# A change to a kernel

A Trainium2 kernel in Tile. Each change is traced through the code before it is run; then its result is given, and at the end why.

## The inputs

From the reference program:

~~~python
D_MODEL = 1024
BATCH = 1
SEQ = 512
DEPTH = 1
N_MEM = 256
BLOCK = 128
FOX_HEADS = 8
FOX_HD = 64
SWA_HEADS = 8
SWA_KV_HEADS = 2
SWA_HD = 64
WINDOW = 128
MEM_HEADS = 4
MEM_HD = 128
N_BRANCH = 3
PEER_HEADS = 8
N_KEYS = 128
N_EXPERTS = N_KEYS * N_KEYS
PEER_QD = 256
PEER_TOPK = 16
PEER_CHUNK = 128
EPS = 1e-6
NEG_INF = -1e30
FOX_W = FOX_HEADS * FOX_HD
SWA_W = SWA_HEADS * SWA_HD
SWA_KV_W = SWA_KV_HEADS * SWA_HD
MEM_W = MEM_HEADS * MEM_HD
IN_WIDTHS = (FOX_W, FOX_W, FOX_W, FOX_HEADS, SWA_W, SWA_KV_W, SWA_KV_W, MEM_W, N_BRANCH * D_MODEL)
IN_COLS = 3 * FOX_W + FOX_HEADS + SWA_W + 2 * SWA_KV_W + MEM_W + N_BRANCH * D_MODEL
kernel_name = 'hybrid_fox_swa_mem_peer_block'
_drawn_inputs = setup_inputs
def setup_inputs(seed: int = 0) -> dict:
    key = jax.random.key(seed)
    ks = jax.random.split(key, 25)
    L = DEPTH
    D = D_MODEL
    def nrm(k, shape, scale):
        return scale * jax.random.normal(k, shape, jnp.float32)
    return {
        'x': nrm(ks[0], (BATCH, SEQ, D), 1.0),
        'mem': nrm(ks[1], (BATCH, N_MEM, D), 1.0),
        'norm1_g': 1.0 + nrm(ks[2], (L, D), 0.02),
        'w_in': nrm(ks[3], (L, D, IN_COLS), D ** -0.5),
        'b_gate': nrm(ks[4], (L, N_BRANCH * D), 0.02),
        'b_forget': 2.0 + nrm(ks[5], (L, FOX_HEADS), 0.5),
        'fox_q_g': 1.0 + nrm(ks[6], (L, FOX_HD), 0.02),
        'fox_k_g': 1.0 + nrm(ks[7], (L, FOX_HD), 0.02),
        'swa_q_g': 1.0 + nrm(ks[8], (L, SWA_HD), 0.02),
        'swa_k_g': 1.0 + nrm(ks[9], (L, SWA_HD), 0.02),
        'swa_sinks': nrm(ks[10], (L, SWA_HEADS), 0.5),
        'mem_norm_g': 1.0 + nrm(ks[11], (L, D), 0.02),
        'w_mem_kv': nrm(ks[12], (L, D, 2 * MEM_W), D ** -0.5),
        'mem_q_g': 1.0 + nrm(ks[13], (L, MEM_HD), 0.02),
        'mem_k_g': 1.0 + nrm(ks[14], (L, MEM_HD), 0.02),
        'w_fox_o': nrm(ks[15], (L, FOX_W, D), FOX_W ** -0.5),
        'w_swa_o': nrm(ks[16], (L, SWA_W, D), SWA_W ** -0.5),
        'w_mem_o': nrm(ks[17], (L, MEM_W, D), MEM_W ** -0.5),
        'w_out': nrm(ks[18], (L, D, D), D ** -0.5),
        'norm2_g': 1.0 + nrm(ks[19], (L, D), 0.02),
        'w_peer_q': nrm(ks[20], (L, D, PEER_HEADS * PEER_QD), D ** -0.5),
        'peer_keys1': nrm(ks[21], (L, PEER_HEADS, N_KEYS, PEER_QD // 2), (PEER_QD // 2) ** -0.5),
        'peer_keys2': nrm(ks[22], (L, PEER_HEADS, N_KEYS, PEER_QD // 2), (PEER_QD // 2) ** -0.5),
        'peer_u': nrm(ks[23], (L, N_EXPERTS, D), D ** -0.5),
        'peer_v': nrm(ks[24], (L, N_EXPERTS, D), (PEER_HEADS * PEER_TOPK) ** -0.5),
    }
def setup_inputs(seed=0):
    import zlib
    import numpy as np
    out = dict(_drawn_inputs(seed))
    spreads = {}
    factors = {'norm1_g': 6.286,
     'b_gate': 8.0,
     'fox_q_g': 8.0,
     'fox_k_g': 8.0,
     'swa_q_g': 8.0,
     'swa_k_g': 8.0,
     'swa_sinks': 105.589,
     'mem_norm_g': 8.0,
     'mem_q_g': 8.0,
     'mem_k_g': 8.0,
     'norm2_g': 47.834}
    for name, (base, spread) in spreads.items():
        noise = np.random.default_rng([zlib.crc32(name.encode()), seed]).standard_normal(out[name].shape)
        drawn = base * np.exp(spread * noise) if base else spread * noise
        out[name] = jnp.asarray(drawn.astype(out[name].dtype))
    for name, factor in factors.items():
        out[name] = (out[name] * factor).astype(out[name].dtype)
    return out
~~~

## The kernel

This version passes the check below. Parts that the changes do not touch are left out, as marked.

~~~python
from contextlib import ExitStack
import concourse.bass as bass
import concourse.tile as tile
from concourse import mybir
from concourse._compat import with_exitstack
F32 = mybir.dt.float32
F32R = mybir.dt.float32r
BF16 = mybir.dt.bfloat16
I32 = mybir.dt.int32
U32 = mybir.dt.uint32
AF = mybir.ActivationFunctionType
OP = mybir.AluOpType
AX = mybir.AxisListType
S, D, NB, KC = 512, 1024, 4, 8
NMEM = 256
EPS = 1e-6
TOPK = 16
PH = 8
NK = 128
NJ = PH * TOPK
NC = 64
GROUPS = ((0,), (1, 2, 3))
BIG = 3
DENSE = (2, 3)
ND = len(DENSE)
TD = 128 * ND
FIRST_U, COVER, DURING, AFTER = 8, 24, 25, 0
KEPT = FIRST_U + COVER
SPILT = (128 - KEPT) // 2
AMONG, UNWEIGHED = 1.0, 14
LAG = FIRST_U + COVER + DURING + AFTER
GA_LATE = 6
URING = 6
VFAR = 3
PLAIN_ROWS, V_EARLY = 12, 5
GQ_AT, GQ_PARTS = 1, 4
RAW_MORE = 5
STEPS_U = 4
SPARE, STEPS_N = 4, 0.8
AHD = 3
GSPLIT = 4
GT = 4
TG = 16
GK = 8
WSLOT = 4 * 264
AHEAD, ROWS_IN, MORE = 4, 5, 2
LATER = 400
PACE = {"search": 9.0, "choose": 8.0, "rows": 3.5}
EARLY_ROWS, PER_ROW = 176, 4.6
@with_exitstack
def tile_block(ctx: ExitStack, tc: tile.TileContext, t: dict, out: bass.AP):
    nc = tc.nc
    V, A, PE, G = nc.vector, nc.scalar, nc.tensor, nc.gpsimd
    consts = ctx.enter_context(tc.tile_pool(name="consts", bufs=1))
    big = ctx.enter_context(tc.tile_pool(name="big", bufs=1))
    small = ctx.enter_context(tc.tile_pool(name="small", bufs=4))
    psum = ctx.enter_context(tc.tile_pool(name="psum", bufs=2, space=bass.MemoryType.PSUM))
    dram = ctx.enter_context(tc.tile_pool(name="dram", bufs=1, space=bass.MemoryType.DRAM))
    wp = ctx.enter_context(tc.tile_pool(name="wp", bufs=3))
    ep = ctx.enter_context(tc.tile_pool(name="ep", bufs=1, side="right"))
    BANKS = {"mm": 2, "tg": 1, "tp": 2, "sc": 2, "acc": 1}
    def bank(tag):
        return psum.tile([128, 512], F32, tag=tag, name=tag, bufs=BANKS[tag])
    side, credit, inside, pace = [iter(())], [0.0], [False], ["search"]
    def pump(part=1.0):
        if inside[0]:
            return
        inside[0] = True
        credit[0] += part * PACE[pace[0]]
        while credit[0] > 0:
            if pace[0] == "search":
                cost = next(side[0], None)
            else:
                with tc.high_priority(-LATER):
                    cost = next(side[0], None)
            if cost is None:
                credit[0] = 0.0
                break
            credit[0] -= cost
        inside[0] = False
    due, share = [0.0], [0.0]
    early, loads = [], [0]
    def load_raw(src, n):
        loads[0] += 1
        pool = early[0] if early and loads[0] % (RAW_MORE + 3) >= 3 else wp
        raw = pool.tile([128, WSLOT], F32, tag="raw", name="raw")
        fill(raw, src, n)
        return raw
    def fill(raw, src, n):
        if len(src.shape) == 3:
            nc.sync.dma_start(raw[:, :n].rearrange("p (c w) -> p c w", c=src.shape[0]), src.rearrange("c p w -> p c w"))
        else:
            nc.sync.dma_start(raw[:, :n], src)
    def load(src, n, w, fetch=None):
        pump()
        raw = (fetch or load_raw)(src, n * w)
        hi = wp.tile([128, WSLOT], F32R, tag="whi", name="whi")
        A.copy(hi[:, :n * w], raw[:, :n * w])
        return raw[:, :n * w], hi[:, :n * w], n, src.shape[0] if len(src.shape) == 3 else 1
    def rest(loaded, pool):
        raw, hi, n, c = loaded
        w = raw.shape[1]
        lo = wp.tile([128, WSLOT], F32R, tag="wlo", name="wlo")[:, :w]
        due[0] += pool
        if due[0] >= 1.0:
            due[0] -= 1.0
            G.tensor_tensor(lo, raw, hi.bitcast(F32), op=OP.subtract)
        else:
            V.tensor_sub(lo, raw, hi.bitcast(F32))
        if c > 1:
            return [x.rearrange("p (c n w) -> p n c w", c=c, n=n) for x in (hi, lo)]
        return [x.rearrange("p (n w) -> p n w", n=n) for x in (hi, lo)]
    def load_split(src, n, w, pool=None, fetch=None):
        return rest(load(src, n, w, fetch), share[0] if pool is None else pool)
    def split(hi, lo, src):
        A.copy(hi, src)
        V.tensor_sub(lo, src, hi.bitcast(F32))
    def mm3(ps, l, r, first=True, last=True):
        (lh, ll), (rh, rl) = l, r
        PE.matmul(ps, lh, rh, start=first, stop=False)
        PE.matmul(ps, lh, rl, start=False, stop=False)
        PE.matmul(ps, ll, rh, start=False, stop=last)
    def small_f(n, tag, bufs=None):
        return small.tile([128, n], F32, tag=tag, name=tag, **({"bufs": bufs} if bufs else {}))
    def wide(tag, nb, dt=F32):
        slot = big.tile([128, (1 if tag == "mg0" else BIG) * D], dt, tag=tag, name=tag)
        return slot[:, :nb * D]
    def by_token(x):
        return x.rearrange("p (b d) -> p b d", d=D)
    def by_k(x):
        return x.rearrange("p (k s) -> p k s", k=KC)
    def chunks(x):
        return [x[:, k] for k in range(x.shape[1])]
    def pair(nb):
        return [by_k(wide(tag, nb, F32R)) for tag in ("hhi", "hlo")]
    xg = by_token(wide("mg0", 1))
    cst = consts.tile([128, 5, 128], F32, name="cst")
    for hf in range(2):
# ... lines 139 to 141 left out
    gcol = consts.tile([128, 46], F32, name="gcol")
    nc.sync.dma_start(gcol, t["g_cols"])
    g1, g2, gm = gcol[:, 0:8], gcol[:, 8:16], gcol[:, 16:24]
    g_fq, g_fk, g_sq, g_sk, g_mq, g_mk = (gcol[:, 24 + i:25 + i] for i in range(6))
    eps = consts.tile([128, 24], F32, name="eps")
    V.memset(eps, EPS)
    mhalf = consts.tile([128, 24], F32, name="mhalf")
    V.memset(mhalf, -0.5)
    def rsqrt_mean(ss, n, size):
        v = small.tile([128, 24], F32, tag="rsv", name="rsv")[:, :n]
        y = small.tile([128, 24], F32, tag="rsy", name="rsy")[:, :n]
        V.scalar_tensor_tensor(v, ss, 1.0 / size, eps[:, :n], op0=OP.mult, op1=OP.add)
        G.tensor_tensor(y, v, mhalf[:, :n], op=OP.pow)
        return y
    def squares(x, dst):
        junk = big.tile([128, D], BF16, tag="junk", name="junk")
        A.activation(junk[:, :x.shape[1]], x, AF.Square, accum_out=dst)
    def new_sums(parts):
        return small.tile([128, BIG, 4], F32, tag="sums", name="sums", bufs=2)[:, :, :parts]
    def factors(sums, nb):
        ss = small_f(BIG, "rss", 2)[:, :nb]
        V.reduce_sum(ss, sums[:, :nb], axis=AX.X)
        return rsqrt_mean(ss, nb, D)
    def diagonals(r, nb):
        dg = small.tile([128, BIG, 128], F32, tag="dg", name="dg", bufs=1)
        for b in range(nb):
            A.activation(dg[:, b], ident, AF.Copy, scale=r[:, b:b + 1])
        return dg
    def turn(xs, g, hi, lo, dg=None, tags=("tp", "sc")):
        w = 128 * len(xs)
        for dc in range(KC):
            ps = bank(tags[dc % len(tags)])
            for b, x in enumerate(xs):
                dst, src = ps[:, b * 128:(b + 1) * 128], x[:, dc * 128:(dc + 1) * 128]
                if dg is None:
                    PE.transpose(dst, src, ident)
                else:
                    PE.matmul(dst, src, dg[:, b], start=True, stop=True)
            A.activation(hi[dc], ps[:, :w], AF.Copy, scale=g[:, dc:dc + 1])
            if lo:
                V.scalar_tensor_tensor(lo[dc], ps[:, :w], g[:, dc:dc + 1], hi[dc].bitcast(F32),
                                       op0=OP.mult, op1=OP.subtract)
    def norm_t(xs, sums, g, hi, lo, tags=("tp", "sc")):
        turn(xs, g, hi, lo, diagonals(factors(sums, len(xs)), len(xs)), tags)
    xsum = new_sums(2)
    for hf in range(2):
        squares(xg[:, 0, hf * 512:(hf + 1) * 512], xsum[:, 0, hf:hf + 1])
    first_w = [load_raw(t["w_skvf"][half], 4 * 264) for half in range(2)]
    nc.sync.dma_start(cst[:, 1:], t["c_mats"][:, 1:])
    pre = ExitStack()
    pp = pre.enter_context(tc.tile_pool(name="pp", bufs=2))
    hT = [chunks(by_k(x)) for x in (ep.tile([128, D], F32R, tag="own", name="own"),
                                    pp.tile([128, D], F32R, name="ownlo", bufs=1))]
    norm_t([xg[:, 0]], xsum, g1, *hT)
    identb = consts.tile([128, 128], BF16, name="identb")
    V.tensor_copy(identb, ident)
    hb = consts.tile([128, 24], F32, name="hb")
    nc.sync.dma_start(hb, t["b_gate_cols"])
    hbh = consts.tile([128, 24], F32, name="hbh")
# ... lines 201 to 204 left out
    grow = consts.tile([128, 16], F32, name="grow")
    rows = t["g_rows"]
    nc.sync.dma_start(grow, bass.AP(tensor=rows.tensor, offset=rows.offset, ap=[[0, 128], [1, 16]]))
    b_forget, sinks = grow[:, 0:8], grow[:, 8:16]
    causb = consts.tile([128, 128], BF16, name="causb")
    V.tensor_copy(causb, caus)
    nsink = consts.tile([128, 8], F32, name="nsink")
    V.tensor_scalar(nsink, sinks, -1.0, None, op0=OP.mult)
    distb = pp.tile([128, 256], BF16, name="distb", bufs=1)
    slope = pp.tile([128, 8, 128], BF16, name="slope", bufs=1)
    raw = wp.tile([128, WSLOT], F32, tag="raw", name="raw")
    nc.sync.dma_start(raw[:, :256], t["c_dist"])
    V.tensor_copy(distb, raw[:, :256])
    for h in range(8):
        A.mul(slope[:, h], ident, 2.0 ** -(h + 1))
    def gemm_nat(lhs, src, n, nb, use, more=None, fetch=None):
        w = [load_split(src[half], 4, n, fetch=fetch) for half in range(2)]
        for b in range(nb):
            ps = bank("mm")[:, :n]
            tok = slice(b * 128, (b + 1) * 128)
            for dc in range(KC):
                wh, wl = (x[:, dc % 4] for x in w[dc // 4])
                mm3(ps, (lhs[0][dc][:, tok], lhs[1][dc][:, tok]), (wh, wl), dc == 0, dc == KC - 1 and not more)
            if more:
                PE.matmul(ps, ones, more, start=False, stop=True)
            use(b, ps)
    def gemm_plain(lhs, src, n, use, fetch):
        ps = bank("mm")[:, :n]
        for half in range(2):
            pump()
            raw = fetch(src[half], 4 * n)
            if len(src[half].shape) == 3:
                w = raw[:, :4 * n].rearrange("p (c k w) -> p k c w", c=src[half].shape[0], k=4)
            else:
                w = raw[:, :4 * n].rearrange("p (k w) -> p k w", k=4)
            for k in range(4):
                dc = 4 * half + k
                PE.matmul(ps, lhs[dc], w[:, k], start=dc == 0, stop=dc == KC - 1)
        use(0, ps)
    def halves(two):
        return two[:, :, :512], two[:, :, 512:]
    def gemm_tr(h, src):
        w = load_split(src, 8, 128)
        ps = bank("mm")[:, :h[0][0].shape[1]]
        for dc in range(KC):
            mm3(ps, (w[0][:, dc], w[1][:, dc]), (h[0][dc], h[1][dc]), dc == 0, dc == KC - 1)
        return ps
    def heads(lhs, src, nb, nh, hd, pad=0, n=None, also=None, fetch=None):
        z = pp.tile([128, BIG, 4 * 66], F32, tag="qn", name="qn")
        z = z[:, :nb, :nh * (hd + pad)].rearrange("p b (h d) -> p b h d", h=nh)
        ss = small_f(BIG * 4, "hss")[:, :nb * nh]
        def use(b, ps):
            A.copy(z[:, b, :, :hd], ps[:, :nh * hd].rearrange("p (h d) -> p h d", h=nh))
            sq = pp.tile([128, 256], F32, tag="sq", name="sq")[:, :nh * hd]
            A.square(sq, ps[:, :nh * hd])
            V.reduce_sum(ss[:, b * nh:b * nh + nh], sq.rearrange("p (h d) -> p h d", h=nh), axis=AX.X)
            if also:
                also(b, ps)
        gemm_nat(lhs, src, n or nh * hd, nb, use, fetch=fetch)
        r = rsqrt_mean(ss, nb * nh, hd)
        for b in range(nb):
            if nb < BIG:
                V.tensor_mul(z[:, b, :, :hd], z[:, b, :, :hd],
                             r[:, b * nh:b * nh + nh, None].to_broadcast([128, nh, hd]))
                continue
            for h in range(nh):
                A.activation(z[:, b, h, :hd], z[:, b, h, :hd], AF.Copy, scale=r[:, b * nh + h:b * nh + h + 1])
        return z
    def tr_heads(dst, qn, g, pieces):
        nb = qn.shape[1]
        w = 128 * nb
        per = 512 // w
        for n, i0 in enumerate(range(0, len(pieces), per)):
            ps = bank(("tg", "tp")[n % 2])
            some = pieces[i0:i0 + per]
            k = some[0](0).shape[1]
            for i, f in enumerate(some):
                for b in range(nb):
                    PE.transpose(ps[:k, i * w + b * 128:i * w + (b + 1) * 128], f(b), ident)
            A.activation(dst[:k, i0:i0 + len(some)], ps[:k, :len(some) * w].rearrange("p (i s) -> p i s", s=w),
                         AF.Copy, scale=g[:k])
    def p_t(p, tiles):
        ps = bank("tp")
        for i in range(tiles):
            PE.transpose(ps[:, i * 128:(i + 1) * 128], p[:, i * 128:(i + 1) * 128], ident)
        pT = pp.tile([128, 512], F32, tag="pT", name="pT")
        A.copy(pT[:, :tiles * 128], ps[:, :tiles * 128])
        return pT
    def new_p():
        return pp.tile([128, 512], F32, tag="p", name="p")
    def new_oT(g):
        return tuple(pp.tile([128, 4, BIG * 128], F32R, tag=n, name=n, bufs=1)[:, :, :128 * len(GROUPS[g])]
                     for n in ("ohi", "olo"))
    def finish(oT, po, den, nh, hd, i0, lb):
        w = nh * hd
        V.reciprocal(den, den)
        o = pp.tile([128, 512], F32, tag="o", name="o", bufs=1)
        V.tensor_mul(o[:, :w].rearrange("p (h d) -> p h d", h=nh), po[:, :w].rearrange("p (h d) -> p h d", h=nh),
                     den[:, :, None].to_broadcast([128, nh, hd]))
        ps = bank("tp")
        for i in range(w // 128):
            PE.transpose(ps[:, i * 128:(i + 1) * 128], o[:, i * 128:(i + 1) * 128], ident)
        dst = slice(i0, i0 + w // 128), slice(lb * 128, (lb + 1) * 128)
        split(oT[0][:, dst[0], dst[1]], oT[1][:, dst[0], dst[1]], ps[:, :w].rearrange("p (u t) -> p u t", t=128))
    sv = pp.tile([128, NB, 128], F32, name="sv", bufs=1)
    skT = pp.tile([128, 1, S], F32, name="skT", bufs=1)
    xf = consts.tile([128, NB, 8], F32, name="xf")
    cum = consts.tile([128, NB, 8], F32, name="cum")
    def skvf(g, hT):
        bl = GROUPS[g]
        nb = len(bl)
        bs = slice(bl[0], bl[0] + nb)
        def also(b, ps):
            A.copy(sv[:, bl[b]], ps[:, 128:256])
            V.tensor_add(xf[:, bl[b]], ps[:, 256:264], b_forget)
        skn = heads(hT, t["w_skvf"], nb, 2, 64, n=264, also=also, fetch=(lambda src, n: first_w.pop(0)) if g == 0 else None)
        tr_heads(skT[:, :, bl[0] * 128:(bl[0] + nb) * 128], skn, g_sk,
                 [lambda b: skn[:, b].rearrange("p h d -> p (h d)")])
        ab = small.tile([128, BIG, 8], F32, tag="ab", name="ab", bufs=2)[:, :nb]
        A.activation(ab, xf[:, bs], AF.Abs)
        A.activation(ab, ab, AF.Exp, scale=-1.0)
        A.activation(ab, ab, AF.Ln, bias=1.0)
        V.scalar_tensor_tensor(xf[:, bs], xf[:, bs], 0.0, ab, op0=OP.min, op1=OP.subtract)
        ps = bank("tg")
        for i, b in enumerate(bl):
            for j in range(b):
                PE.matmul(ps[:, i * 8:i * 8 + 8], ones, xf[:, j], start=j == 0, stop=False)
            PE.matmul(ps[:, i * 8:i * 8 + 8], tri, xf[:, b], start=b == 0, stop=True)
        V.tensor_copy(cum[:, bs].rearrange("p b h -> p (b h)"), ps[:, :nb * 8])
    def memory():
        mx = by_token(wide("mg1", 2))
        for b in range(2):
            nc.sync.dma_start(mx[:, b], t["mem"][b * 128:(b + 1) * 128])
        mT = [chunks(big.tile([128, BIG * D], F32R, tag=tag, name="mT")[:, :KC * NMEM].rearrange(
# ... lines 339 to 348 left out
    mkT = pp.tile([128, 4, NMEM], F32, name="mkT", bufs=1)
    mv = pp.tile([128, 2, 512], F32, name="mv", bufs=1)
    fkT, fv = {}, {}
    def new_q(g):
        return pp.tile([128, 4, BIG * 128], F32, tag="qT", name="qT", bufs=1)[:, :, :128 * len(GROUPS[g])]
    def fox_qkv(g, c, hT):
# ... lines 355 to 357 left out
        if g == 0:
            fkT[c] = pp.tile([128, 4, S], F32, tag="kT", name="kT")
            fv[c] = pp.tile([128, NB, 256], F32, tag="v", name="v")
# ... lines 361 to 390 left out
    def window_q(g, hT):
        qT = new_q(g)
        qs = [heads(hT, t["w_nat"][6 + c], len(GROUPS[g]), 4, 64) for c in range(2)]
        for c, qn in enumerate(qs):
            tr_heads(qT[:, 2 * c:2 * c + 2], qn, g_sq,
                     [lambda b, i=i: qn[:, b, 2 * i:2 * i + 2, :].rearrange("p h d -> p (h d)") for i in range(2)])
        return qT
# ... lines 398 to 427 left out
    def memory_q(g, hT):
        qT = new_q(g)
        qs = [heads(hT, t["w_nat"][8 + c], len(GROUPS[g]), 2, 128) for c in range(2)]
        for c, qn in enumerate(qs):
            tr_heads(qT[:, 2 * c:2 * c + 2], qn, g_mq, [lambda b, h=h: qn[:, b, h, :] for h in range(2)])
        return qT
# ... lines 434 to 454 left out
    def new_g(w):
        return pp.tile([128, BIG * 128], F32, tag="g", name="g", bufs=KC)[:, :w]
    def gates(g, i, hT, ccs=range(4)):
        gs = []
        for cc in ccs:
            c0 = 8 * i + 2 * cc
            if len(GROUPS[g]) == 1:
                bias = pp.tile([128, 256], F32, tag="sq", name="bias")
# ... lines 463 to 474 left out
        def gated(dst, g, ps):
            if i == 0:
                V.scalar_tensor_tensor(dst, g, 1.0, ps, op0=OP.add, op1=OP.mult)
            else:
                V.scalar_tensor_tensor(g, g, 1.0, ps, op0=OP.add, op1=OP.mult)
                V.tensor_add(dst, dst, g)
# ... lines 481 to 495 left out
    def mixers(g, hT):
# ... lines 497 to 520 left out
        mT = [by_k(ep.tile([128, D], F32, tag="own", name="own"))] if nb == 1 else pair(nb)
        if nb == 1:
            for q in range(2):
                ps = bank("tp")
                for i in range(4):
                    PE.transpose(ps[:, i * 128:(i + 1) * 128], merged[:, (4 * q + i) * 128:(4 * q + i + 1) * 128], ident)
                ps, dst = ps.rearrange("p (k s) -> p k s", k=4), slice(4 * q, 4 * q + 4)
                A.activation(mT[0][:, dst], ps, AF.Copy, scale=0.5)
        else:
            for ct, src in enumerate(chunks(by_k(merged))):
                A.activation(mT[0][:, ct], src, AF.Copy, scale=0.5)
                V.scalar_tensor_tensor(mT[1][:, ct], src, 0.5, mT[0][:, ct].bitcast(F32),
                                       op0=OP.mult, op1=OP.subtract)
        mT = [chunks(x) for x in mT]
        x1, sums = by_token(wide(f"mg{g}", nb)), new_sums(4)
        for c in range(4):
            xs = [new_g(256) for _ in range(nb)]
            cols = slice(c * 256, c * 256 + 256)
            for lb, b in enumerate(GROUPS[g]):
                nc.sync.dma_start(xs[lb], t["x"][b * 128:(b + 1) * 128, cols])
            def use(b, ps):
                V.tensor_add(x1[:, b, cols], xs[b], ps)
                squares(x1[:, b, cols], sums[:, b, c:c + 1])
            if nb == 1:
                gemm_plain(mT[0], t["w_out"][c], 256, use, load_raw)
            else:
                gemm_nat(mT, t["w_out"][c], 256, nb, use)
        return x1, sums
    x1, gate, acts, eidx, chosen, h2n = {}, {}, {}, {}, {}, {}
    rstd = ep.tile([128, NB], F32, name="rstd")
    for b in (0, 1):
        eidx[b] = ep.tile([128, NJ], I32, name=f"eidx{b}")
        acts[b] = ep.tile([128, NJ], F32, name=f"acts{b}")
    gates_of = [ep.tile([128, len(bl), TOPK, PH], F32, name=f"gate{g}") for g, bl in enumerate(GROUPS)]
    for g, bl in enumerate(GROUPS):
        for i, b in enumerate(bl):
            gate[b] = gates_of[g][:, i].rearrange("p s h -> p (s h)")
            if b in DENSE:
                chosen[b] = [ep.tile([128, NJ], F32, name=f"e{i}_{b}") for i in (1, 2)]
    class Found:
        def __init__(self, pool, nb):
            self.ids = [pool.tile([128, nb, PH, TOPK], U32, name=f"ids{i}") for i in range(2)]
            self.best = pool.tile([128, nb, PH, TOPK], F32, name="best")
            self.pos = pool.tile([128, nb, PH, TOPK], U32, name="pos")
    ROWS = ((0, 1, 16, 0), (1, 3, 8, 16), (4, 4, 4, 40), (8, 8, 1, 56))
    def search(qq, h2T, f, nb, fetch=None):
        def top16(v, i, src, n):
            tmp = qq.tile([128, 128], F32, tag="tmp", name="tmp")
            V.max(v[:, 0:8], src)
            V.max_index(i[:, 0:8], v[:, 0:8], src)
            V.match_replace(tmp[:, :n], v[:, 0:8], src, -3.0e38)
            V.max(v[:, 8:16], tmp[:, :n])
            V.max_index(i[:, 8:16], v[:, 8:16], tmp[:, :n])
        pairs = {}
        def candidates(v12):
            cand = qq.tile([128, nb, NC], F32, tag="cand", name="cand")
            for i0, ni, nj, c0 in ROWS:
                G.tensor_tensor(cand[:, :, c0:c0 + ni * nj].rearrange("p b (i j) -> p b i j", j=nj),
                                v12[:, :, 0, i0:i0 + ni, None].to_broadcast([128, nb, ni, nj]),
                                v12[:, :, 1, None, :nj].to_broadcast([128, nb, ni, nj]), op=OP.add)
            return cand
        def top_pairs(h):
            if h not in pairs:
                return
            cand = pairs.pop(h)
            for b in range(nb):
                top16(f.best[:, b, h], f.pos[:, b, h], cand[:, b], NC)
                yield 1.2
        def scores(h):
            s = []
            keys = qq.tile([128, 2, NK], F32, tag="keys", name="keys")
            nc.sync.dma_start(keys, t["keysT"][:, 2 * h:2 * h + 2])
            qp = qq.tile([128, 2, 128 * nb], F32, tag="qp", name="qp")
            if nb == 1:
                q = qq.tile([128, 256], F32, tag="q", name="q")
                gemm_plain(h2T, halves(t["w_pq"][2 * h:2 * h + 2]), 256, lambda b, ps: A.copy(q, ps), fetch)
                ps = bank("tg")
                for half in range(2):
                    PE.transpose(ps[:, half * 128:(half + 1) * 128], q[:, half * 128:(half + 1) * 128], ident)
                A.copy(qp.rearrange("p i s -> p (i s)"), ps[:, :256])
            else:
                for half in range(2):
                    A.copy(qp[:, half], gemm_tr(h2T, t["w_pq"][2 * h + half]))
            for half in range(2):
                ps = bank("sc")
                for b in range(nb):
                    PE.matmul(ps[:, b * 128:(b + 1) * 128], qp[:, half, b * 128:(b + 1) * 128], keys[:, half],
                              start=True, stop=True)
                sc = qq.tile([128, nb, NK], F32, tag="s", name="s", bufs=2 * (deep + 1))
                A.copy(sc.rearrange("p b k -> p (b k)"), ps[:, :128 * nb])
                s.append(sc)
            return s
        deep = 1 if nb == 1 else 2
        ready = [scores(h) for h in range(deep)]
        for h in range(PH):
            s = ready.pop(0)
            if h + deep < PH:
                ready.append(scores(h + deep))
            v12 = qq.tile([128, nb, 2, TOPK], F32, tag="v12", name="v12")
            for b in range(nb):
                for half in range(2):
                    top16(v12[:, b, half], f.ids[half][:, b, h], s[half][:, b], NK)
                    yield 1.6
            yield from top_pairs(h - 1)
            pairs[h] = candidates(v12)
        yield from top_pairs(PH - 1)
    def weigh(pool, f, g):
        nb = len(GROUPS[g])
        ex = pool.tile([128, nb, PH, TOPK], F32, name="ex")
        V.tensor_sub(ex, f.best, f.best[:, :, :, 0:1].to_broadcast([128, nb, PH, TOPK]))
        for b in range(nb):
            bf = ex[:, b].rearrange("p h s -> p (h s)")
            A.activation(bf, bf, AF.Exp, scale=rstd[:, GROUPS[g][b]:GROUPS[g][b] + 1])
        yield 0.4
        den = small.tile([128, BIG * PH], F32, tag="gden", name="gden", bufs=1)[:, :nb * PH]
        dv = den.rearrange("p (b h) -> p b h", b=nb)
        V.reduce_sum(dv, ex, axis=AX.X)
# ... lines 638 to 642 left out
    def iota_of(pool):
        x = pool.tile([128, TOPK * NJ // 2], F32, name="iota_k")
        nc.sync.dma_start(x, t["c_iota_k"])
        return x.bitcast(BF16).rearrange("p (k s) -> p k s", k=TOPK)
    def choose(bp, f, lb, iota_k, dst):
        def new(tag, dt=F32):
            return bp.tile([128, PH, TOPK], dt, tag=tag, name=tag)
        sh, p3, p2, ri, rj = new("sh", U32), new("p3"), new("p2"), new("ri"), new("rj")
        V.tensor_scalar(sh, f.pos[:, lb], 3, None, op0=OP.logical_shift_right)
        V.tensor_scalar(p3, sh, -1.0, 0.0, op0=OP.add, op1=OP.max)
        V.tensor_scalar(sh, f.pos[:, lb], 2, None, op0=OP.logical_shift_right)
        V.tensor_copy(p2, f.pos[:, lb])
        yield 0.6
        V.scalar_tensor_tensor(p3, sh, -6.0, p3, op0=OP.add, op1=OP.max)
        V.scalar_tensor_tensor(ri, p2, -48.0, p3, op0=OP.add, op1=OP.max)
        yield 0.4
        V.tensor_scalar(rj, ri, 4.0, 24.0, op0=OP.mult, op1=OP.add)
        V.tensor_scalar(p3, ri, 8.0, 8.0, op0=OP.mult, op1=OP.add)
        V.scalar_tensor_tensor(rj, ri, 16.0, rj, op0=OP.mult, op1=OP.min)
        yield 0.6
        V.scalar_tensor_tensor(rj, ri, 48.0, rj, op0=OP.add, op1=OP.min)
        V.tensor_tensor(rj, rj, p3, op=OP.min)
        V.tensor_sub(rj, p2, rj)
        for i, r in enumerate((ri, rj)):
            yield 0.6
            rb = bp.tile([128, TOPK, PH], BF16, tag="rb", name="rb")
            V.tensor_copy(rb, r.rearrange("p h s -> p s h"))
            idb = bp.tile([128, TOPK, PH], BF16, tag="idb", name="idb")
            V.tensor_copy(idb, f.ids[i][:, lb].rearrange("p h k -> p k h"))
            hot = bp.tile([128, TOPK, TOPK, PH], BF16, tag="hot", name="hot")
            hv = hot.rearrange("p k s h -> p k (s h)")
            V.tensor_tensor(hv, rb.rearrange("p s h -> p (s h)")[:, None, :].to_broadcast([128, TOPK, NJ]),
                            iota_k, op=OP.is_equal)
            yield 1.6
            V.tensor_tensor(hot, hot, idb[:, :, None, :].to_broadcast([128, TOPK, TOPK, PH]), op=OP.mult)
            yield 1.4
            for n in (8, 4, 2):
                V.tensor_add(hv[:, :n], hv[:, :n], hv[:, n:2 * n])
            V.tensor_add(dst[i], hv[:, 0], hv[:, 1])
            yield 1.4
    def numbers_of(pool, f, lb, b, iota_k):
        g2r = pool.tile([128, D], F32, name="g2r")
        row = t["g2_row"]
        nc.sync.dma_start(g2r, bass.AP(tensor=row.tensor, offset=row.offset, ap=[[0, 128], [1, D]]))
        e = [pool.tile([128, NJ], F32, tag=f"e{i}", name=f"e{i}") for i in range(2)]
        yield from choose(pool, f, lb, iota_k, e)
        V.scalar_tensor_tensor(e[0], e[0], float(NK), e[1], op0=OP.mult, op1=OP.add)
        V.tensor_copy(eidx[b], e[0])
        if b == 0:
            h2n[0] = h2n[1] = ep.tile([128, D], F32, tag="own", name="own")
        V.scalar_tensor_tensor(h2n[b], x1[b], rstd[:, b:b + 1], g2r, op0=OP.mult, op1=OP.mult)
        yield 1.3
    JOBS = [(b, tab, j) for b in (0, 1) for tab in "uv" for j in range(NJ)]
    known, issued, done, ahead, flying, rpool = [2 * NJ], [0], [0], [AHEAD], {}, []
    def step(apart=False):
        while issued[0] < min(known[0], done[0] + ahead[0] + 1):
            n = issued[0]
            issued[0] += 1
            b, tab, j = JOBS[n]
            if ahead[0] > AHEAD and n % (ROWS_IN + MORE) >= ROWS_IN:
                r = wp.tile([128, WSLOT], F32, tag="raw", name="row")[:, :D]
            else:
                r = rpool[0].tile([128, D], F32, tag="row", name="row", bufs=ROWS_IN)
            G.indirect_dma_start(out=r, out_offset=None, in_=t["peer_" + tab],
                                 in_offset=bass.IndirectOffsetOnAxis(ap=eidx[b][:, j:j + 1], axis=0))
            flying[n] = r
        n = done[0]
        done[0] += 1
        b, tab, j = JOBS[n]
        r, c = flying.pop(n), slice(j, j + 1)
        if tab == "u":
            scr = big.tile([128, D], BF16, tag="junk", name="scr")
            tc.keep_in_program_order(
                V.scalar_tensor_tensor(scr, r, 1.0, h2n[b], op0=OP.mult, op1=OP.mult, accum_out=acts[b][:, c]))
            if j == NJ - 1:
                A.activation(acts[b], acts[b], AF.Gelu)
                V.tensor_mul(acts[b], acts[b], gate[b])
        elif apart:
            A.activation(r, r, AF.Copy, scale=acts[b][:, c])
            G.tensor_tensor(x1[b], x1[b], r, op=OP.add)
        else:
            tc.keep_in_program_order(
                V.scalar_tensor_tensor(x1[b], r, acts[b][:, c], x1[b], op0=OP.mult, op1=OP.add))
    def beside():
        kept = ExitStack()
        f = Found(kept.enter_context(tc.tile_pool(name="ia", bufs=1, side="right")), 1)
        with tc.tile_pool(name="qa", bufs=2, side="right") as qq:
            h2T = chunks(qq.tile([128, KC, 128], F32, name="aT", bufs=1))
            turn([x1[0]], g2, h2T, None)
            V.tensor_copy(rstd[:, 0:1], factors(sums, 1))
            yield 0.0
            lent, turns = by_token(wide("mg1", BIG)), [0]
            def fetch(src, n):
                i = turns[0] % (BIG + 1)
                turns[0] += 1
                raw = lent[:, i] if i < BIG else qq.tile([128, D], F32, tag="raw", name="raw", bufs=1)
                fill(raw, src, n)
                return raw
            yield from search(qq, h2T, f, 1, fetch)
        pace[0] = "choose"
        share[0] = 0.0
        with tc.tile_pool(name="ca", bufs=1, side="right") as pool:
            iota_k = iota_of(pool)
            yield from weigh(pool, f, 0)
            yield from numbers_of(pool, f, 0, 0, iota_k)
        kept.close()
        pace[0], share[0] = "rows", 0.0
        credit[0] += 20.0
        rpool.append(ctx.enter_context(tc.tile_pool(name="rows", bufs=1, side="right")))
        while done[0] < EARLY_ROWS:
            step()
            yield 1.4
    later = []
    def get_x():
        xg, xsum = by_token(wide("mg1", BIG)), new_sums(1)
        for lb, b in enumerate(GROUPS[1]):
            nc.sync.dma_start(xg[:, lb], t["x"][b * 128:(b + 1) * 128])
            squares(xg[:, lb], xsum[:, lb])
        hT = [chunks(x) for x in pair(BIG)]
        norm_t([xg[:, b] for b in range(BIG)], xsum, g1, *hT)
        later.append(hT)
    with tc.tile_pool(name="ra", bufs=RAW_MORE, side="right") as ra:
        early.append(ra)
        xb, sums = mixers(0, hT)
        early.pop()
    x1[0] = xb[:, 0]
    hT, = later
    side[0] = beside()
    next(side[0])
    share[0] = 0.5
    xb, sums = mixers(1, hT)
    side[0] = iter(())
    for lb, b in enumerate(GROUPS[1]):
        x1[b] = xb[:, lb]
    pre.close()
    dp = ctx.enter_context(tc.tile_pool(name="dp", bufs=2))
    build = ExitStack()
    found = build.enter_context(tc.tile_pool(name="ib", bufs=1))
    gq, acc, late, v_raw, u_raw = {}, {}, [], {}, {}
    soon = dp.tile([128, LAG + 1 - GA_LATE, TD], F32, name="ga", bufs=1)
    def ga(k):
        s = k % (LAG + 1)
        return soon[:, s] if s <= LAG - GA_LATE else late[0][:, s - (LAG + 1 - GA_LATE)]
    def fetch_u(k):
        if not FIRST_U <= k < NK:
            return
        s = (k - FIRST_U) % URING
        if s % BIG == 0 or not u_ring[s // BIG]:
            if k - FIRST_U < URING:
                u_ring[s // BIG] = by_token(wide(("hhi", "hlo")[s // BIG], BIG))
        u_raw[k] = u_ring[s // BIG][:, s % BIG]
        nc.sync.dma_start(u_raw[k], t["uT"][k])
    u_ring, u_next = [None, None], [FIRST_U]
    def fetch_u_to(k):
        while u_next[0] <= min(k, NK - 1):
            fetch_u(u_next[0])
            u_next[0] += 1
    def dense_u(k):
        if k < FIRST_U:
            w = load_raw(t["uT"][k], D)[:, :D]
        else:
            fetch_u_to(k + URING - 1)
            w = u_raw.pop(k)
        w = w.rearrange("p (n w) -> p n w", n=KC)
        yield
        ps = bank("mm")
        for dc in range(KC):
            PE.matmul(ps[:, :TD], w[:, dc], h2f[dc], start=dc == 0, stop=dc == KC - 1)
            yield
        A.activation(ga(k), ps[:, :TD], AF.Gelu)
    f = Found(found, BIG)
    h2T = [chunks(x) for x in pair(BIG)]
    h2f = chunks(dp.tile([128, KC, TD], F32, name="h2f", bufs=1))
    k_u, share[0] = 0, 0.0
    with tc.tile_pool(name="qb", bufs=2) as qq:
        turn([x1[b] for b in GROUPS[1]], g2, *h2T)
        spent, dg, credit[0] = 0.0, None, 0.0
        for cost in search(qq, h2T, f, BIG):
            spent += cost
            if dg is None and spent > 12.0:
                V.tensor_copy(rstd[:, 1:NB], factors(sums, BIG))
                dg = diagonals(rstd[:, 2:NB], ND)
                turn([x1[b] for b in DENSE], g2, h2f, None, dg)
            credit[0] += cost
            while credit[0] >= PER_ROW and NJ <= done[0] < known[0]:
                credit[0] -= PER_ROW
                with tc.high_priority(-LATER):
                    step(apart=True)
            if k_u < FIRST_U and spent > 104.0 / FIRST_U * (k_u + 1):
                list(dense_u(k_u))
                k_u += 1
    assert k_u == FIRST_U, (k_u, spent)
    cp = build.enter_context(tc.tile_pool(name="cp", bufs=1))
    ctx.enter_context(tc.manual_schedule(engines={mybir.EngineType.Pool, mybir.EngineType.DVE, mybir.EngineType.PE}))
    gd = [dram.tile([128, 128 // TG, NK * TG], F32, name=f"gd{i}") for i in range(ND)]
    slots, sides, stage = {}, {}, {}
    numbers = bank("tg")[:, :NK]
    V.tensor_copy(numbers, iota)
    iota_k = iota_of(cp)
    def turn_block(i):
        ps = bank("acc")
        b = DENSE[i]
        for k, src in enumerate((*chosen[b], gate[b])):
            PE.transpose(ps[:, k * 128:(k + 1) * 128], src, ident)
        eT = sp.tile([128, 3, 128], F32, tag="eT", name="eT", bufs=2)
        A.copy(eT.rearrange("p a b -> p (a b)"), ps[:, :384])
        slots[i] = eT
    def tokens(n):
        i, q = divmod(n, 128 // GT)
        return i, q * GT, slice(q * GT, (q + 1) * GT)
    def build_sides(n):
        i, _, ts = tokens(n)
        eT = slots[i]
        o = sp.tile([128, 2, GT, NK], F32, tag="o", name="o", bufs=AHD + 1)
        V.tensor_tensor(o, numbers[:, None, None, :].to_broadcast([128, 2, GT, NK]),
                        eT[:, :2, ts, None].to_broadcast([128, 2, GT, NK]), op=OP.is_equal)
        for u in range(GT):
            A.activation(o[:, 0, u], o[:, 0, u], AF.Copy, scale=eT[:, 2, ts.start + u:ts.start + u + 1])
        sides[n] = o
    def spread(n):
        i, t0, _ = tokens(n)
        o = sides.pop(n)
        if t0 % TG == 0:
            stage[0] = [wp.tile([128, WSLOT], F32, tag=tag, name="st")[:, :SPILT * TG].rearrange(
                "p (k t) -> p k t", t=TG) for tag in ("whi", "wlo")]
        ps = bank(("sc", "tp")[n % 2]).rearrange("p (t k) -> p t k", t=4)
        for u in range(GT):
            PE.matmul(ps[:, u], o[:, 1, u], o[:, 0, u], start=True, stop=True)
        c = t0 % TG
        kept = soon[:, :KEPT, i * 128 + t0:i * 128 + t0 + GT]
        V.tensor_mul(kept, ps[:, :, :KEPT].rearrange("p t k -> p k t"), kept)
        for hf in range(2):
            k0 = KEPT + hf * SPILT
            A.copy(stage[0][hf][:, :, c:c + GT], ps[:, :, k0:k0 + SPILT].rearrange("p t k -> p k t"))
        if c + GT == TG:
            for hf in range(2):
# ... lines 879 to 881 left out
    def get_gates(k, part):
        k -= k % GK
        if not KEPT <= k < NK or not 0 <= part < GQ_PARTS:
            return
        if part == 0:
            gq["raw"] = gp[0].tile([128, ND, 128 // TG, GK * TG], F32, tag="gq", name="gq")
            gq[k] = gq["raw"].rearrange("p i g (k t) -> p (i g) k t", k=GK)
        n = ND * (128 // TG) // GQ_PARTS
        i, g = divmod(part * n, 128 // TG)
        nc.sync.dma_start(gq["raw"][:, i, g:g + n], gd[i][:, g:g + n, k * TG:(k + GK) * TG])
    def fetch_v(k):
        if k < NK:
            pool, n = (gp[0], 1) if k % SPARE == SPARE - 1 else (wp, None)
            tag = "last" if n else "raw"
            raw = pool.tile([128, D if n else WSLOT], F32, tag=tag, name=tag, **({"bufs": n} if n else {}))
            v_raw[k] = raw[:, :D]
            nc.sync.dma_start(v_raw[k], t["peer_v"][k * NK:(k + 1) * NK])
    def operands(k):
        fetch_v(k + VFAR)
        get_gates(k + GK, k % GK - GQ_AT)
        raw, a = v_raw.pop(k), ga(k)
# ... lines 903 to 906 left out
        ah = gp[0].tile([128, TD], F32R, tag="ah", name="ah")
        al = gp[0].tile([128, TD], F32R, tag="al", name="al")
        A.copy(ah, a)
        hi = wp.tile([128, WSLOT], F32R, tag="whi", name="whi")[:, :D]
        A.copy(hi, raw)
        w = [x[:, 0] for x in rest((raw, hi, 1, 1), 0.0)]
        V.tensor_sub(al, a, ah.bitcast(F32))
        return w, ah, al
    def dense_v(k, w, ah, al):
        if k == 0:
            tags = ["tp", "tp", "sc", "sc"]
            for i in range(ND):
                for hf in range(2):
                    acc[i, hf] = bank(tags.pop())
        for i in range(ND):
            tok = slice(i * 128, i * 128 + 128)
            for hf in range(2):
                d = slice(hf * 512, hf * 512 + 512)
                mm3(acc[i, hf], (ah[:, tok], al[:, tok]), (w[0][:, d], w[1][:, d]), k == 0, k == NK - 1)
    NBAT = ND * 128 // GT
    PER = 128 // GT
# ... lines 928 to 933 left out
    credit[0] = 0.0
    for job in (*(choose(cp, f, lb, iota_k, chosen[DENSE[lb - 1]]) for lb in (1, 2)), numbers_of(cp, f, 0, 1, iota_k)):
        for cost in job:
# ... lines 937 to 940 left out
    known[0] = len(JOBS)
    build.close()
    lp = ctx.enter_context(tc.tile_pool(name="late", bufs=1))
    late.append(lp.tile([128, GA_LATE, TD], F32, name="late"))
    spreading = ExitStack()
    sp = spreading.enter_context(tc.tile_pool(name="sp", bufs=1))
# ... lines 947 to 950 left out
    credit[0] = 0.0
# ... lines 952 to 977 left out
    gp = [ctx.enter_context(tc.tile_pool(name="gp", bufs=2))]
# ... lines 979 to 997 left out
def _layout(i):
    import numpy as np
    i = {k: np.ascontiguousarray(v) for k, v in i.items()}
    f = np.float32
    def chunks(w, width):
        k, n = w.shape
        return np.ascontiguousarray(
            w.reshape(k // 128, 128, n // width, width).transpose(2, 1, 0, 3)).reshape(n // width, 128, -1)
    def halves(w, width):
        return np.stack([chunks(w[:512], width), chunks(w[512:], width)], axis=1)
# ... lines 1008 to 1032 left out
    def col(v, n):
        return np.concatenate([v] * n + [np.ones(128 - n * len(v), f)])[:, None]
# ... lines 1035 to 1049 left out
    def words(v):
        half = (v.astype(f).view(np.uint32) >> 16).astype(np.uint16)
        return np.tile(half.view(f)[None], (128, 1))
# ... lines 1053 to 1055 left out
def kernel(**inputs):
# ... lines 1057 to 1061 left out
    for name, a in _layout(inputs).items():
        arrays[f"in_{name}_dram"] = a
        aps[name] = nc.dram_tensor(f"in_{name}_dram", a.shape, mybir.dt.from_np(a.dtype), kind="ExternalInput").ap()
    res = nc.dram_tensor("out_0_dram", (S, D), F32, kind="ExternalOutput").ap()
# ... lines 1066 to 1070 left out
~~~

## The check

Each version is built for the chip and then run in the instruction-level simulator with its race detector on. The run must end, and the outputs must be finite and agree with the reference within bounds. A version can fail by a data race, a semaphore race, a deadlock, NaN or inf, wrong values, a read of memory that it has not written, or a refusal by the build. The simulator fills memory that was never written with NaN and refuses most reads of bytes that still belong to an earlier tile. Tile gives a tile its slot at its first write; tiles of one tag take their slots in the order in which the code first writes them, while other ready work may be reordered; a deadlock over slots is found when the kernel is built.

## Change 1, to the kernel above

~~~diff
--- before.py
+++ after.py
@@ -46,7 +46,7 @@
 AHEAD, ROWS_IN, MORE = 4, 5, 2
 LATER = 400
 PACE = {"search": 9.0, "choose": 8.0, "rows": 3.5}
-EARLY_ROWS, PER_ROW = 176, 4.6
+EARLY_ROWS, PER_ROW, PER_SUM = 176, 1e9, 4.6
 @with_exitstack
 def tile_block(ctx: ExitStack, tc: tile.TileContext, t: dict, out: bass.AP):
     nc = tc.nc
@@ -248,6 +248,13 @@
         ps = bank("mm")[:, :h[0][0].shape[1]]
         for dc in range(KC):
             mm3(ps, (w[0][:, dc], w[1][:, dc]), (h[0][dc], h[1][dc]), dc == 0, dc == KC - 1)
+        return ps
+    def plain_tr(h, src, fetch):
+        pump()
+        w = fetch(src, D)[:, :D].rearrange("p (n w) -> p n w", n=KC)
+        ps = bank("mm")[:, :h[0].shape[1]]
+        for dc in range(KC):
+            PE.matmul(ps, w[:, dc], h[dc], start=dc == 0, stop=dc == KC - 1)
         return ps
     def heads(lhs, src, nb, nh, hd, pad=0, n=None, also=None, fetch=None):
         z = pp.tile([128, BIG, 4 * 66], F32, tag="qn", name="qn")
@@ -600,7 +607,7 @@
                 A.copy(qp.rearrange("p i s -> p (i s)"), ps[:, :256])
             else:
                 for half in range(2):
-                    A.copy(qp[:, half], gemm_tr(h2T, t["w_pq"][2 * h + half]))
+                    A.copy(qp[:, half], plain_tr(h2T, t["w_pq"][2 * h + half], fetch))
             for half in range(2):
                 ps = bank("sc")
                 for b in range(nb):
@@ -718,8 +725,12 @@
                 A.activation(acts[b], acts[b], AF.Gelu)
                 V.tensor_mul(acts[b], acts[b], gate[b])
         elif apart:
-            A.activation(r, r, AF.Copy, scale=acts[b][:, c])
-            G.tensor_tensor(x1[b], x1[b], r, op=OP.add)
+            if not summed:
+                summed.append(ep.tile([128, D], F32, tag="own", name="own"))
+                A.activation(summed[0], r, AF.Copy, scale=acts[b][:, c])
+            else:
+                A.activation(r, r, AF.Copy, scale=acts[b][:, c])
+                G.tensor_tensor(summed[0], summed[0], r, op=OP.add)
         else:
             tc.keep_in_program_order(
                 V.scalar_tensor_tensor(x1[b], r, acts[b][:, c], x1[b], op0=OP.mult, op1=OP.add))
@@ -752,7 +763,7 @@
         while done[0] < EARLY_ROWS:
             step()
             yield 1.4
-    later = []
+    later, summed = [], []
     def get_x():
         xg, xsum = by_token(wide("mg1", BIG)), new_sums(1)
         for lb, b in enumerate(GROUPS[1]):
@@ -811,13 +822,19 @@
             yield
         A.activation(ga(k), ps[:, :TD], AF.Gelu)
     f = Found(found, BIG)
-    h2T = [chunks(x) for x in pair(BIG)]
+    h2T = chunks(by_k(wide("hhi", BIG)))
     h2f = chunks(dp.tile([128, KC, TD], F32, name="h2f", bufs=1))
     k_u, share[0] = 0, 0.0
     with tc.tile_pool(name="qb", bufs=2) as qq:
-        turn([x1[b] for b in GROUPS[1]], g2, *h2T)
-        spent, dg, credit[0] = 0.0, None, 0.0
-        for cost in search(qq, h2T, f, BIG):
+        turn([x1[b] for b in GROUPS[1]], g2, h2T, None)
+        turns = [0]
+        def fetch(src, n):
+            turns[0] += 1
+            raw = wp.tile([128, WSLOT], F32, tag=("whi", "wlo")[turns[0] % 2], name="raw")
+            fill(raw, src, n)
+            return raw
+        spent, dg, credit[0], sums_due = 0.0, None, 0.0, 0.0
+        for cost in search(qq, h2T, f, BIG, fetch):
             spent += cost
             if dg is None and spent > 12.0:
                 V.tensor_copy(rstd[:, 1:NB], factors(sums, BIG))
@@ -827,11 +844,18 @@
             while credit[0] >= PER_ROW and NJ <= done[0] < known[0]:
                 credit[0] -= PER_ROW
                 with tc.high_priority(-LATER):
+                    step()
+            sums_due += cost
+            while sums_due >= PER_SUM and NJ <= done[0] < known[0]:
+                sums_due -= PER_SUM
+                with tc.high_priority(-LATER):
                     step(apart=True)
             if k_u < FIRST_U and spent > 104.0 / FIRST_U * (k_u + 1):
                 list(dense_u(k_u))
                 k_u += 1
     assert k_u == FIRST_U, (k_u, spent)
+    if summed:
+        V.tensor_add(x1[0], x1[0], summed[0])
     cp = build.enter_context(tc.tile_pool(name="cp", bufs=1))
     ctx.enter_context(tc.manual_schedule(engines={mybir.EngineType.Pool, mybir.EngineType.DVE, mybir.EngineType.PE}))
     gd = [dram.tile([128, 128 // TG, NK * TG], F32, name=f"gd{i}") for i in range(ND)]
~~~

### Trace

1. The diff in order.
 - Constants: `PER_ROW` becomes 1e9, and `PER_SUM` is 4.6.
 - `plain_tr`: new helper. It fetches one 128 x 1024 weight slab and issues eight plain fp32 matmuls into `bank("mm")`.
 - `scores`, the `nb > 1` arm: `plain_tr` replaces `gemm_tr`, and `fetch` is now passed.
 - `step(apart=True)`: the sum goes to `summed[0]`, a new `ep` tile of tag `own`, [128, 1024] F32, instead of to `x1[b]`.
 - `summed = []` is created beside `later`.
 - `h2T` for the second group: one `hhi` tile in F32, without `hlo`. `turn` gets `lo=None`.
 - A local `fetch` draws from tags `wlo` and `whi` of `wp`.
 - The search loop: `step()` on `PER_ROW`, and `step(apart=True)` on `PER_SUM`.
 - After the loop: `V.tensor_add(x1[0], x1[0], summed[0])`.

2. Constants and loop. The printed search yields, per head, 3 blocks x 2 halves x 1.6 = 9.6, plus 3 x 1.2 = 3.6 for the pairs, so 13.2 per head and 105.6 in all. `credit[0]` never reaches 1e9, so the plain `step()` there is dead. `sums_due` passes 4.6 for the first time at the third yield (4.8) and about 22 times in total. The condition `NJ <= done[0] < known[0]` asks for 128 <= done < 256. `beside` runs up to `EARLY_ROWS` = 176. The lines that drive it inside `mixers` are partly left out, but the constant names its endpoint. From 176, 22 steps end at job 197, all of them `v` jobs of block 0. The assertion `k_u == FIRST_U` needs spent > 104.0, and 105.6 meets it as before.

3. `plain_tr`. Is each operand legal and written? `fetch(src, D)` returns a [128, 1056] F32 tile whose first 1024 columns `fill` loads by DMA. The view `(n w) -> n w` with n = 8 gives a 128-column stationary operand per `dc`. `h[dc]` is [128, 384] F32, and the output is 384 fp32 columns, 1536 bytes, inside one 2 KiB bank. The start flag falls on dc 0 and the stop flag on dc 7. Both operands are F32, as in `gemm_plain`. Output goes through `A.copy` into `qp[:, half]`, 384 wide. This closes on shapes.

4. The fetch ring. Odd calls take `wlo`, even ones `whi`, each with 3 buffers in `wp`. There are 16 calls: 2 for each of 8 heads. Does a consumer hold a slot across a later allocation? Each slab is read by its own eight matmuls, which are written before the next fetch. Call 7 takes `wlo` a fourth time and waits only for call 1's matmuls. No cycle. The slot size is the same 1056 words as the F32R tiles of those tags.

5. `h2T`. `wide("hhi", BIG)` is a 3072-word F32 tile. `by_k` gives 8 chunks of 384, and `turn` fills each through `A.activation(hi[dc], ...)`. With `lo` None the split is skipped. The old pair from `mixers(1)` uses the same tags and its reads precede. The U ring takes `hhi` and `hlo` again only from k = 8 on, after the search. Nothing reads `hlo` here, so no stale read arises.

6. `summed`. Is it initialised? The first `apart` step writes all 1024 columns by `A.activation(summed[0], r, ...)`, and later ones add on GpSimd, SBUF only. The guard `if summed` holds after 22 steps. The arithmetic is sound: the sum over jobs 176 to 197 is added to `x1[0]` once. What remains is the slot.

7. The `own` tag in `ep`, `bufs=1`. Its users in written order are:
 - `hT`'s high half of group 0;
 - `mT` of the single-block group;
 - `h2n[0] = h2n[1] = ep.tile([128, D], F32, tag="own", name="own")`, made in `numbers_of` for b = 0;
 - now `summed[0]`.
 The first two are finished with before group 1's work. The question is whether the third is finished when the fourth is first written.

8. The last accessor of the `h2n` tile. For block 0, its reads are jobs 0 to 127, done by then. But the name `h2n[1]` is the very same tile. `numbers_of(cp, f, 0, 1, iota_k)`, written after the search, runs `V.scalar_tensor_tensor(h2n[b], x1[b], rstd[:, b:b + 1], g2r, ...)` with b = 1. There the `if b == 0` line is skipped, so no new tile is made. After it, jobs 256 to 383 read it: `V.scalar_tensor_tensor(scr, r, 1.0, h2n[b], ...)`. So the tile lives until job 383, far past the search. Before the change the apart arm wrote `x1[b]` and made no fourth `own` tile, so this late reuse hurt nothing.

9. Following the slot. There is one buffer. Tile releases a tile after all of its accessors, so `summed[0]`'s first write (job 176) waits for job 383's read of `h2n`. What does job 383 wait for?
 - `V.tensor_add(x1[0], x1[0], summed[0])` needs `summed[0]`, so it cannot run before the slot is freed.
 - Jobs 198 to 255 are later `v` jobs of block 0. They accumulate into `x1[0]`, in the plain arm by `V.scalar_tensor_tensor(x1[b], r, acts[b][:, c], x1[b], ...)`, and so follow that add.
 - The gathered row of job 176 is read by the blocked `A.activation`, so its row slot stays held. Rows come from a ring of `ROWS_IN` = 5 slots (with `raw` slots of `wp` added once `ahead` grows), first written in job order. Jobs 176, 177, 178, 179 and 180 fill the five, and job 181 finds none free.
 - Jobs 256 to 383 need rows after those, so none can be fetched.
 The cycle is: `summed[0]` first write -> release of `h2n` -> jobs 256..383 -> row slots -> jobs 176 and up -> `summed[0]`. The wait is on a release that lies behind the waiter.

10. Could reordering break the cycle? The release needs jobs 256 to 383, and those depend on row slots taken in written order, as well as `keep_in_program_order` on DVE. Pool and DVE are also under `manual_schedule` for that part, so no ready order puts them ahead of the earlier jobs written in it. Could the number of steps be zero, leaving `summed` empty? Only if done stood below 128 or at 256, which `EARLY_ROWS = 176` does not suggest.

11. Remaining places. PSUM tags `mm`, `tg`, `tp`, `sc` keep their counts. GpSimd's `tensor_tensor` reads two SBUF tiles, so the Trainium skill's bar on PSUM does not touch it. `tensor_add` takes SBUF operands only. SBUF growth is nil, since `own` keeps its 4 KiB slot.

12. Weighing. The plain-precision search carries a smaller numeric risk of different expert picks, but it could only be met in a run. The slot cycle is met on every schedule and at build, so it ranks first. The forecast is a deadlock over the single `own` slot between `summed[0]` and the shared `h2n` tile.

Verdict before the run: it deadlocks (chance of passing: 4 in 100).

### Result

The version deadlocked.

~~~text
DeadlockException: Deadlock detected!
Tile own_8063 (needed by I-8064, InstActivation from kernel.py::730) is waiting for a slot of tag 'own' (without tag= or offset=, a tile's tag is its name) of pool 'ep' (bufs=1); all of that tag's slots are held by own_3109.
Tile row_8083 (needed by I-8086, InstDMACopy from kernel.py::713) is waiting for a slot of tag 'row' (without tag= or offset=, a tile's tag is its name) of pool 'rows' (bufs=5); all of that tag's slots are held by row_7043, row_7048, row_7086, row_7091, row_8059.
If the tiles on a line above must be live at the same time, raise bufs= for their tag or give some of them another tag.
  line 1090, in kernel: with _tile.TileContext(nc, schedule_with_timeline_sim=True) as tc:
~~~

## Trying a fix

Step 9 found this cycle. Tile `own_8063` is `summed[0]`, first written by I-8064, job 176; `own_3109` is the shared `h2n` tile. Four prefetched rows and `row_8059` fill `rows`, so `row_8083`, job 181, waits. The sum needs a slot whose holder finishes earlier: idle `hlo`.

~~~diff
--- before.py
+++ after.py
@@ -727,5 +727,5 @@
         elif apart:
             if not summed:
-                summed.append(ep.tile([128, D], F32, tag="own", name="own"))
+                summed.append(wide("hlo", 1))
                 A.activation(summed[0], r, AF.Copy, scale=acts[b][:, c])
             else:
~~~

The previous `hlo` user is the second group's `mT`, whose matmuls finish before job 176 needs anything. The next printed one is the U ring, after `tensor_add` has read the sum. No wait then lies behind its waiter, and no space is added. Left-out lines could use `hlo` earlier, though step 5 finds none. The plain fp32 search may still pick different experts or miss a bound. Both risks weigh less than the closed cycle. Chance of passing: 85 in 100.

The patched version passed the check.

The run confirms that moving `summed[0]` off `own` cures the fault for the check; the patched version was not run on a chip. No part of the change is lost. The U slabs for k = 11 to 13 now wait in `hlo` for `tensor_add`. The forecast's "before job 176 needs anything" is too strong: job 176's row is gathered earlier, in `beside`. A separate `ep` tag would cost 4 KiB more per partition.

## Why change 1 failed

The rule, from the code's pool and the message: a tag with `bufs=1` frees its slot only after the earlier tile's last accessor. A tile whose first write comes before that accessor can wait for it only if the accessor does not depend on the write, directly or through other waits, here the wait for the five row slots. The kernel before the change shared `h2n[0] = h2n[1]` safely, because no further `own` tile comes after it in the printed lines.

On a chip. The build stops while the instructions are being ordered, so no program exists and nothing reaches a chip.

The trace in hindsight. Steps 7 to 9 decided it: the `own` users listed in order, the shared `h2n` tile alive to job 383, and the five rows that fill up before job 181. Step 2's 176 at the start of the search rests on partly left-out `mixers` lines, and step 9's plain arm for jobs 198 to 255 on left-out driving lines; the cycle needs neither. The numeric doubt of step 12 about the plain-precision search is settled for the check: the patched version keeps that search and passed.

To carry over. When a change adds a tile to a tag with `bufs=1`, find the last accessor of the tag's preceding tile under every name bound to it; a name like `h2n[1]` aliased to it can carry its life past the new tile's first write. That is a deadlock only if this accessor in turn waits for the new tile's write, directly or through other waits, such as those for other tiles' slots.
